# A change to a kernel

A Trainium2 kernel in Tile. Each change is traced through the code before it is run; then its result is given, and at the end why.

## The inputs

From the reference program:

~~~python
D_MODEL = 1024
BATCH = 1
SEQ = 512
DEPTH = 1
CTX_LEN = 256
GRID_W = 64
D_MIX = D_MODEL
D_ATTN = D_MIX // 2
D_CONV = D_MIX - D_ATTN
HEAD_DIM = 64
N_Q_HEADS = D_ATTN // HEAD_DIM
N_KV_HEADS = 2
GROUP = N_Q_HEADS // N_KV_HEADS
ROPE_AXIS_DIM = HEAD_DIM // 2
ROPE_THETA = 10000.0
Q_BLOCK = 128
CONV_WIDTH = 31
CONV_PAD = (CONV_WIDTH - 1) // 2
EPS = 1e-6
Q_LO, Q_HI = 0, D_ATTN
K_LO, K_HI = Q_HI, Q_HI + N_KV_HEADS * HEAD_DIM
V_LO, V_HI = K_HI, K_HI + N_KV_HEADS * HEAD_DIM
ZA_LO, ZA_HI = V_HI, V_HI + D_ATTN
GLU_LO, GLU_HI = ZA_HI, ZA_HI + 2 * D_CONV
ZC_LO, ZC_HI = GLU_HI, GLU_HI + D_CONV
D_IN = ZC_HI
DEPTH_2 = 2
BLOCK_Q = 128
LN_EPS = 1e-5
N_SB_HEADS = D_MODEL // (2 * HEAD_DIM)
N_DSA_HEADS = D_MODEL // (2 * HEAD_DIM)
N_IDX_HEADS = 4
IDX_DIM = 64
DSA_TOPK_MAX = 256
N_DIFF_HEADS = D_MODEL // (2 * HEAD_DIM)
DIFF_DIM = HEAD_DIM
D_FF = ((-(-8 * D_MODEL // 3)) + 255) // 256 * 256
SB_W = N_SB_HEADS * HEAD_DIM
DSA_W = N_DSA_HEADS * HEAD_DIM
def setup_inputs(seed=0):
    out = dict(first_inputs(seed))
    for name, value in second_inputs(seed + 1).items():
        if name != "x":
            out[name + "_2"] = value
    return out
def setup_inputs(seed=0):
    import zlib
    import numpy as np
    out = dict(_drawn_inputs(seed))
    spreads = {}
    factors = {'ctx': 3.462,
     'b_mod': 3.222,
     'norm_w': 3.027,
     'q_norm_w': 8.0,
     'k_norm_w': 8.0,
     'conv_b': 7.337,
     'conv_ln_w': 4.039,
     'conv_ln_b': 8.0,
     'b_pw': 6.151,
     'b_mod_2': 3.605,
     'lam_q1_2': 5.914,
     'lam_k1_2': 4.616,
     'lam_q2_2': 4.326,
     'lam_k2_2': 8.0,
     'subln_g_2': 23.225}
    for name, (base, spread) in spreads.items():
        noise = np.random.default_rng([zlib.crc32(name.encode()), seed]).standard_normal(out[name].shape)
        drawn = base * np.exp(spread * noise) if base else spread * noise
        out[name] = jnp.asarray(drawn.astype(out[name].dtype))
    for name, factor in factors.items():
        out[name] = (out[name] * factor).astype(out[name].dtype)
    return out
~~~

## The kernel

This version passes the check below. Parts that the changes do not touch are left out, as marked.

~~~python
import math
import numpy as np
import concourse.bacc as bacc
import concourse.bass as bass
import concourse.tile as tile
from concourse import mybir
from concourse.bass_utils import run_bass_kernel_spmd
F = mybir.dt.float32
R = mybir.dt.float32r
BF = mybir.dt.bfloat16
I32 = mybir.dt.int32
AF = mybir.ActivationFunctionType
OP = mybir.AluOpType
AX = mybir.AxisListType.X
PSUM = bass.MemoryType.PSUM
P = 128
T = 512
D = 1024
KT = D // P
CTX = 256
DFF = 2816
FT = DFF // P
CW = 31
TOPK = 128
ALPHA = 4.0 ** 0.25
NEG = -1.0e30
TWO_PI = 2.0 * math.pi
VECS = {}
def _vec_layout():
    off = 0
    for name, n in (
        ("norm_w", 8), ("b_mod", 24), ("conv_w", 4 * CW), ("conv_b", 4), ("conv_ln_w", 4), ("conv_ln_b", 4),
        ("b_pw", 4), ("q_norm_w", 1), ("k_norm_w", 1), ("c", 8), ("c_ctx", 8), ("c_2", 8), ("b_mod_2", 96),
        ("ln_mix_g", 16), ("ln_mix_b", 16), ("ln_ffn_g", 16), ("ln_ffn_b", 16), ("subln_g", 1),
        ("lam", 256), ("inv", 1),
    ):
        VECS[name] = (off, n)
        off += n
    return off
NVEC = _vec_layout()
ROPE_PERM = np.concatenate([np.arange(0, 16), np.arange(32, 48), np.arange(16, 32), np.arange(48, 64)])
SHUF = [(i + 16) % 32 for i in range(32)]
class Kern:
    def __init__(self, nc, tc, d, dbg=None):
        self.nc, self.tc, self.d, self.dbg = nc, tc, d, dbg
        self.n = 0
        self.fill = []
    def nm(self, s):
        self.n += 1
        return f"{s}_{self.n}"
    def t(self, tag, bufs, name, dt=F, shape=(P, T)):
        return self.ph.tile(list(shape), dt, tag=tag, bufs=bufs, name=self.nm(name))
    def L(self, name):
        return self.lnp.tile([P, 256], F, tag="l", name=self.nm(name))
    def H(self, name):
        return self.hp.tile([P, T], R, tag="h", name=self.nm(name))
    def S(self, name, n=8):
        return self.sml.tile([P, n], F, tag="S", name=self.nm(name))
    def C(self, name, shape, dt=F):
        return self.cst.tile(list(shape), dt, tag=name, name=name)
    def pg(self, name="g"):
        return self.psg.tile([P, T], F, tag="g", name=self.nm(name))
    def ps(self, name="s"):
        w, n = self.pcfg["s"]
        return self.pph.tile([P, w * T], F, tag="s", bufs=n, name=self.nm(name))
    def pt(self, name="t"):
        return self.pph.tile([P, T], F, tag="t", bufs=self.pcfg["t"], name=self.nm(name))
    def pm(self, name="m"):
        return self.pph.tile([P, T], F, tag="m", bufs=self.pcfg["m"], name=self.nm(name))
    def vec(self, name, i=0, n=1):
        o, _ = VECS[name]
        return self.v[:, o + i:o + i + n]
    def low(self, n=4000):
        return self.tc.high_priority(-n)
    def boost(self, n=3000):
        return self.tc.high_priority(n)
    def tick(self, n=1):
        for _ in range(n):
            if self.fill:
                self.fill.pop(0)()
    def mm(self, out, lhsT, rhs, start, stop):
        self.nc.tensor.matmul(out, lhsT, rhs, start=start, stop=stop, skip_group_check=True)
    def hi(self, out, src, eng="act"):
        if eng == "act":
            self.nc.scalar.copy(out, src)
        else:
            self.nc.vector.tensor_copy(out, src)
    def lo(self, out, src, hi, eng="dve"):
        e = self.nc.vector if eng == "dve" else self.nc.gpsimd
        e.tensor_sub(out, src, hi.bitcast(F))
    def tt(self, out, a, b, op, eng="dve"):
        e = self.nc.vector if eng == "dve" else self.nc.gpsimd
        e.tensor_tensor(out, a, b, op)
    def stt(self, out, a, s, b, op0, op1):
        self.nc.vector.scalar_tensor_tensor(out, a, s, b, op0=op0, op1=op1)
    def ts(self, out, a, s1, s2=None, op0=OP.mult, op1=None, eng="dve"):
        e = self.nc.vector if eng == "dve" else self.nc.gpsimd
        if op1 is None:
            e.tensor_scalar(out, a, s1, None, op0=op0)
        else:
            e.tensor_scalar(out, a, s1, s2, op0=op0, op1=op1)
    def act_(self, out, a, f, bias=0.0, scale=1.0, accum=None):
        kw = {} if accum is None else {"accum_out": accum}
        self.last = self.nc.scalar.activation(out, a, f, bias=bias, scale=scale, **kw)
        return self.last
    def exp_ln_tables(self):
        with self.tc.issue_after(self.last.ins):
            self.nc.scalar.preload_act_table_set("natural_log_exp_and_others")
    def dump(self, name, ap):
        if self.dbg is not None and name in self.dbg:
            self.nc.sync.dma_start(self.dbg[name], ap)
    def load_w(self, src, nel, eh="act", el="pool"):
        raw = self.wraw.tile([P, 1024], F, tag="wr", name=self.nm("wr"))
        self.nc.sync.dma_start(raw[:, :nel], src)
        wh = self.whl.tile([P, 1024], R, tag="wh", name=self.nm("wh"))
        wl = self.whl.tile([P, 1024], R, tag="wl", name=self.nm("wl"))
        with self.boost():
            self.hi(wh[:, :nel], raw[:, :nel], eh)
            self.lo(wl[:, :nel], raw[:, :nel], wh[:, :nel], el)
        return wh, wl
    def gemm(self, out, w, xs, sl, start=True, stop=True):
        wh, wl = w
        nk = len(xs)
        for i, (xh, xl) in enumerate(xs):
            a = slice(i * P, (i + 1) * P)
            self.mm(out, wh[:, a], xh[:, sl], start and i == 0, False)
            self.mm(out, wh[:, a], xl[:, sl], False, False)
            self.mm(out, wl[:, a], xh[:, sl], False, stop and i == nk - 1)
    def gemm_full(self, src, xs, sl, name="g", eh="act", el="pool"):
        p = self.pg(name)
        n = sl.stop - sl.start
        K = len(xs)
        for k0 in range(0, K, 8):
            k1 = min(K, k0 + 8)
            w = self.load_w(src[:, k0 * P:k1 * P], (k1 - k0) * P, eh, el)
            self.gemm(p[:, :n], w, xs[k0:k1], sl, start=k0 == 0, stop=k1 == K)
        self.tick()
        return p
    def gemm_v(self, src, xs, name, put):
        ws = [self.load_w(src[kh], 1024) for kh in range(2)]
        for tp in range(2):
            p = self.pg(name)
            for t in range(2):
                tok = slice((2 * tp + t) * P, (2 * tp + t + 1) * P)
                o = p[:, t * 256:(t + 1) * 256]
                for kh in range(2):
                    wh, wl = ws[kh]
                    for i in range(4):
                        xh, xl = xs[4 * kh + i]
                        b = slice(i * 256, (i + 1) * 256)
                        f, e = kh == 0 and i == 0, kh == 1 and i == 3
                        self.mm(o, xh[:, tok], wh[:, b], f, False)
                        self.mm(o, xl[:, tok], wh[:, b], False, False)
                        self.mm(o, xh[:, tok], wl[:, b], False, e)
            with self.boost():
                put(tp, p)
            self.tick()
    def setup(self):
        nc, d = self.nc, self.d
        self.v = self.C("vec", [P, NVEC])
        nc.sync.dma_start(self.v, d["vec"])
        self.ident = self.C("ident", [P, P])
        nc.sync.dma_start(self.ident, d["ident"])
        self.identb = self.C("identb", [P, P], BF)
        nc.vector.tensor_copy(self.identb, self.ident)
        self.ones = self.C("ones", [P, P])
# ... lines 167 to 220 left out
        self.act_(self.c2, sn, AF.Sin, bias=self.halfpi, scale=-1.0)
    def silu_col(self, cols, st):
        self.nc.vector.memset(st, 0.0)
        for i, c in enumerate(cols):
            self.act_(st[:, :, i], c, AF.Silu)
        return st
    def mod_round(self, src, st, nch, bias, out, raws=(("wm", 2, 1024),)):
# ... lines 228 to 258 left out
        return [(lambda k=k, j2=j2: step(k, j2)) for k in range(KT) for j2 in range(0, nch, 2)] + [end]
    def mods2(self, l, raw):
        m = self.C(f"mod2_{l}", [P, 48])
        rounds = []
# ... lines 263 to 265 left out
            def plus(r=r):
                for i in ((8,), (16,), (32, 40))[r]:
                    self.ts(m[:, i:i + 8], m[:, i:i + 8], 1.0, None, OP.add)
# ... lines 269 to 271 left out
    def rstd(self, out, src, eps, scale, t, newton=True):
        epst = {1e-6: self.eps6, 1e-5: self.eps5}[eps]
        self.act_(t, src, AF.Ln, bias=epst, scale=scale)
        self.act_(out, t, AF.Exp, scale=-0.5)
        if newton:
            self.stt(t, out, -0.5 * scale, out, OP.mult, OP.mult)
            self.stt(t, src, eps / scale, t, OP.add, OP.mult)
            self.stt(out, t, 1.5, out, OP.add, OP.mult)
    def block1(self, x):
        nc, d = self.nc, self.d
        ALL = slice(0, T)
# ... lines 283 to 325 left out
        for i in range(2):
            self.stt(A1[i], m1[i][:, 8:16], 1.0, nw, OP.add, OP.mult)
        def norm_split(src, w, a, b, oh, ol, eng, el):
            t = gt("un")
            if eng == "act":
                self.act_(t[:, :w], src, AF.Identity, bias=b, scale=a)
            else:
                self.ts(t[:, :w], src, a, b, OP.mult, OP.add)
            self.hi(oh, t[:, :w], "dve")
            self.lo(ol, t[:, :w], oh, el)
# ... lines 336 to 350 left out
        gate = m1[0][:, 16:24]
        r2, md = self.mods2(0, [[("qst", 4, T)]] * 3)
        self.fill = self.mod_round(d["w_mod"][:, :, 2048:3072], st, 2, self.vec("b_mod", 16, 8), [gate], [("qst", 4, T)]) + r2[0]
        W = d["w_in1"]
# ... lines 355 to 360 left out
        def head_norm(p, wcol, n, pool=None):
            sq = gt("hsq")
            self.act_(sq[:, :n], p, AF.Square)
            pp = (pool or self.pt)("hss")
            self.mm(pp[:, :n], self.blk, sq[:, :n], True, True)
            rs = gt("hrs")
            self.rstd(rs[:, :n], pp[:, :n], 1e-6, 1.0 / 64, sq[:, :n])
            self.stt(rs[:, :n], p, wcol, rs[:, :n], OP.mult, OP.mult)
            return rs
        KX = [[self.t("kv", 9, "kxh", R), self.t("kv", 9, "kxl", R)] for j in range(2)]
        KC = [self.t("kv", 9, "kc", R) for j in range(2)]
        KC = [[t[:, 0:CTX], t[:, CTX:T]] for t in KC]
        V = [self.t("kv", 9, "V", R) for j in range(3)]
        def vslot(i, j):
            return V[i // 2][:, (i % 2) * 256 + j * 128:(i % 2) * 256 + (j + 1) * 128]
        def put_kv(kn, n, dst):
            for j in range(2):
                a = slice(64 * j, 64 * j + 64)
                o = slice(64 - 64 * j, 128 - 64 * j)
                kh, kl = dst[j]
                self.hi(kh[a], kn[a, :n], "act")
                self.hi(kh[o], kn[a, :n], "dve")
                self.lo(kl[a], kn[a, :n], kh[a], "dve")
                self.lo(kl[o], kn[a, :n], kh[a], "dve")
        def put_v(p, n, i0):
            vs = gt("vs")
            self.act_(vs[:, :n], p, AF.Copy, scale=0.5)
            t = self.pt("vt")
            for i in range(n // P):
                nc.tensor.transpose(t[:, i * P:(i + 1) * P], vs[:, i * P:(i + 1) * P], self.ident)
            for i in range(n // P):
                dst = V[(i0 + i) // 2][:, ((i0 + i) % 2) * 256:((i0 + i) % 2 + 1) * 256].rearrange("p (j h e) -> p j h e", j=2, h=2)
                s = t[:, i * P:(i + 1) * P].rearrange("p (j e) -> p j e", j=2)
                self.hi(dst[:, :, 0, :], s, "act")
                self.lo(dst[:, :, 1, :], s, dst[:, :, 0, :], "dve")
# ... lines 396 to 407 left out
        cat = [None] * 8
        zs = [None] * 4
        gl = [None] * 4
        cv = [None] * 4
        def silu2(p, tag, bufs, name):
            t = self.t(tag, bufs, name)
            self.act_(t, p, AF.Tanh, scale=0.5)
            self.stt(t, t, 1.0, p, OP.add, OP.mult)
            return t
        def glu(i):
            pb = self.gemm_full(W[14 + i], u, ALL, "gb")
            sg = self.t("cvt", 1, "sg")
            with self.boost():
                self.act_(sg, pb, AF.Tanh, scale=0.5)
            pa = self.gemm_full(W[10 + i], u, ALL, "ga")
            gl[i] = self.t("gl", 4, "glu")
            with self.boost():
                self.stt(gl[i], sg, 1.0, pa, OP.add, OP.mult)
# ... lines 426 to 452 left out
        def attend(m):
            oh, ol = self.t("cat", 8, "cath", R), self.t("cat", 8, "catl", R)
            for hh in range(2):
                stq = qst[2 * m + hh]
                j = (2 * m + hh) // 4
                o = None
                for half in range(2):
                    pr = self.attend_probs(stq, half, KX[j], KC[j])
                    pts = []
                    for k2 in range(3):
                        t = self.pt("pt")
                        for kt in (2 * k2, 2 * k2 + 1):
                            for qt in range(2):
                                c = (kt % 2) * 256 + qt * P
                                nc.tensor.transpose(t[:, c:c + P], pr[qt][:, kt * P:(kt + 1) * P], self.ident)
                        ph, pl = self.t("pt", 8, "ph", R), self.t("pt", 8, "pl", R)
                        self.hi(ph, t, "act")
                        self.lo(pl, t, ph, "dve")
                        pts.append((ph, pl))
                    if o is None:
                        o = self.pt("o1")
                    oo = o[:, half * 256:(half + 1) * 256]
                    for kt in range(6):
                        c = slice((kt % 2) * 256, (kt % 2 + 1) * 256)
                        ph, pl = pts[kt // 2]
                        self.mm(oo, vslot(kt, j), ph[:, c], kt == 0, False)
                        self.mm(oo, vslot(kt, j), pl[:, c], False, kt == 5)
                self.head_out(o, hh, oh, ol, zs[m])
            cat[m] = (oh, ol)
        glu(0)
        with self.low():
            conv(0)
        self.tick(8)
        wk = self.load_w(W[4], 1024)
        p = self.pg("kc")
        self.gemm(p[:, :CTX], wk, uc, slice(0, CTX))
        put_kv(head_norm(p[:, :CTX], self.vec("k_norm_w"), CTX), CTX, KC)
        p = self.pg("kx")
        self.gemm(p, wk, u, ALL)
        kr = head_norm(p, self.vec("k_norm_w"), T)
        self.rope(kr, self.c1, self.s1, kr, gt)
        put_kv(kr, T, KX)
        wv = self.load_w(W[5], 1024)
        p = self.pg("vc")
        self.gemm(p[:, :CTX], wv, uc, slice(0, CTX))
        put_v(p[:, :CTX], CTX, 4)
        p = self.pg("vx")
        self.gemm(p, wv, u, ALL)
        put_v(p, T, 0)
        self.tick(100)
        query_gate(0)
        for m in range(4):
            attend(m)
            if m < 3:
                glu(m + 1)
                with self.low():
                    (conv_pool if m + 1 == 2 else conv)(m + 1)
                query_gate(m + 1)
        zc = [silu2(self.gemm_full(W[18 + i], u, ALL, "zc"), "gl", 4, "zcs") for i in range(4)]
        self.tick(100)
        self.fill = r2[1] + r2[2]
        for m in range(KT):
            p = self.pg("ya")
            self.gemm(p, self.load_w(d["w_out"][m][:, 0:512], 512), cat[:4], ALL)
            self.stt(x[m], p, gate[:, m:m + 1], x[m], OP.mult, OP.add)
            self.tick(2)
        with self.boost():
            for sl in (slice(0, 256), slice(256, 512)):
                sm = self.L("lsum")
                for i in range(4):
                    self.ln_sum(sm, cv, i, sl)
                self.ln_core(cv, sl, 1e-6, sm, 512)
            yl = []
            for i in range(4):
                self.ts(cv[i], cv[i], self.vec("conv_ln_w", i), self.vec("conv_ln_b", i), OP.mult, OP.add)
                sl = silu2(cv[i], "gt", 4, "ys")
                h, l = self.t("pt", 8, "yh", R), self.t("pt", 8, "yl", R)
                self.hi(h, sl, "dve")
                self.lo(l, sl, h, "pool")
                yl.append((h, l))
        for i in range(4):
            pw = self.gemm_full(d["w_pw"][i], yl, ALL, "pw")
            y = zc[i]
            self.stt(y, pw, bpw2[:, i:i + 1], y, OP.add, OP.mult)
            h, l = self.t("kv", 9, "cath", R), self.t("kv", 9, "catl", R)
            self.act_(h, y, AF.Copy, scale=0.25)
            self.stt(l, y, 0.25, h.bitcast(F), OP.mult, OP.subtract)
            cat[4 + i] = (h, l)
            self.tick(2)
        return cat, gate, md
    def attend_probs(self, stq, half, kx, kc):
        nc = self.nc
        sc = None
        sx = []
        for qt in range(2):
            qs = stq[:, (2 * half + qt) * P:(2 * half + qt + 1) * P]
            s = self.ps("s1")
            self.mm(s, qs, kx[0], True, False)
            self.mm(s, qs, kx[1], False, True)
            sx.append(s)
        sc = self.ps("s1c")
        for qt in range(2):
            qs = stq[:, (2 * half + qt) * P:(2 * half + qt + 1) * P]
# ... lines 556 to 574 left out
    def rope(self, src, c, s, out, tm):
        sh = tm("sh")
        self.nc.vector.stream_shuffle(sh, src, SHUF)
        self.tt(out, src, c, OP.mult, "pool")
        self.tt(sh, sh, s, OP.mult, "dve")
        self.tt(out, out, sh, OP.add, "pool")
    def rope_psum(self, p, scale, tm):
        out = tm("rp")
        with self.boost():
            self.act_(out, p, AF.Copy, scale=scale)
        self.rope(out, self.c2, self.s2, out, tm)
        return out
    def split_stack(self, src, bufs):
        t1, t2 = self.t("qst", bufs, "qa", R), self.t("qst", bufs, "qb", R)
        self.hi(t1[0:64], src[0:64], "act")
        self.hi(t2[64:128], src[64:128], "act")
        self.lo(t1[64:128], src[0:64], t1[0:64], "dve")
        self.lo(t2[0:64], src[64:128], t2[64:128], "dve")
        return t1, t2
    def softmax(self, s, e, n):
        nc = self.nc
        m = self.S("m")
        nc.vector.tensor_reduce(m[:, 0:1], s, axis=AX, op=OP.max, negate=True)
        self.act_(e[:, :n], s, AF.Exp, bias=m[:, 0:1], accum=m[:, 1:2])
        nc.vector.reciprocal(m[:, 2:3], m[:, 1:2])
        self.ts(e[:, :n], e[:, :n], m[:, 2:3], 1.0, OP.mult, OP.mult, "pool")
        return e
    def head_out(self, o, hh, oh, ol, zs=None):
        nc = self.nc
        a = slice(64 * hh, 64 * hh + 64)
        f = self.t("o", 2, "of")
        b = slice(64 - 64 * hh, 128 - 64 * hh)
        nc.scalar.copy(f[b], o[64:128])
        self.tt(f[a], o[0:64], f[b], OP.add)
        if zs is not None:
            self.tt(f[a], f[a], zs[a], OP.mult, "pool")
        self.hi(oh[a], f[a], "act")
        self.lo(ol[a], f[a], oh[a], "dve")
    def ln_sum(self, sm, r, i, sl):
        if i == 1:
            self.tt(sm, r[0][:, sl], r[1][:, sl], OP.add)
        elif i > 1:
            self.tt(sm, sm, r[i][:, sl], OP.add)
    def ln_core(self, r, sl, eps, sm, n):
        nt = len(r)
        p = self.pt("lmean")
        self.mm(p[:, 0:256], self.nmean[n], sm, True, True)
        q = p[:, 256:512]
        acc = [None, None]
        for i in range(nt):
            self.tt(r[i][:, sl], r[i][:, sl], p[:, 0:256], OP.add)
            sq = self.L("lsq")
            self.act_(sq, r[i][:, sl], AF.Square)
            j = i % 2
            if acc[j] is None:
                acc[j] = sq
            else:
                self.tt(acc[j], acc[j], sq, OP.add)
        for j in range(2):
            self.mm(q, self.ones, acc[j], j == 0, j == 1)
        rs = self.L("lrs")
        self.rstd(rs, q, eps, 1.0 / n, sm)
        for i in range(nt):
            self.tt(r[i][:, sl], r[i][:, sl], rs, OP.mult)
    def hsplit(self, src, a, b, oh, ol, tm, el="pool"):
        h = tm("h")
        self.act_(h, src, AF.Identity, bias=b, scale=a)
        self.hi(oh, h, "dve")
        self.lo(ol, h, oh, el)
    def affine(self, name, g, b, sc, sh):
        a, c = self.C(name + "a", [P, 8]), self.C(name + "c", [P, 8])
        self.tt(a, g, sc, OP.mult)
        self.tt(c, b, sc, OP.mult)
        self.tt(c, c, sh, OP.add)
        return a, c
    def even(self, h):
        nc, d = self.nc, self.d
        ALL = slice(0, T)
        W = d["w_even"]
        gt = lambda n, dt=F: self.t("gt", 5, n, dt)
        kk = self.rope_psum(self.gemm_full(W[12], h, ALL, "kk"), 1.0, gt)
        KD = [self.t("kd", 5, "kdh", R), self.t("kd", 5, "kdl", R)]
        KI = [self.t("kd", 5, "kih", R), self.t("kd", 5, "kil", R)]
        for (kh, kl), a, o in ((KD, slice(0, 64), slice(64, 128)), (KI, slice(64, 128), slice(0, 64))):
# ... lines 659 to 669 left out
        VD = self.t("kd", 5, "vd", R)
# ... lines 671 to 677 left out
        for m in range(2):
            qi += list(self.split_stack(self.rope_psum(self.gemm_full(W[13 + m], h, ALL, "qi"), 0.125, gt), 4))
        mask = [self.m_qk]
        for qt in range(1, 4):
            n = (qt + 1) * P
            acc = self.t("sc", 3, "sc")
            for hh in range(4):
                s = self.ps("ix")
                qs = qi[hh][:, qt * P:(qt + 1) * P]
                self.mm(s[:, :n], qs, KI[0][:, :n], True, False)
                self.mm(s[:, :n], qs, KI[1][:, :n], False, True)
                if hh == 0:
                    self.ts(acc[:, :n], s[:, :n], 0.0, wix[:, qt, hh:hh + 1], OP.max, OP.mult)
                else:
                    rl = self.t("at", 12, "rl")
                    self.act_(rl[:, :n], s[:, :n], AF.Relu)
                    self.stt(acc[:, :n], rl[:, :n], wix[:, qt, hh:hh + 1], acc[:, :n], OP.mult, OP.add)
            with self.low(1500):
                nc.gpsimd.affine_select(acc[:, :n], acc[:, :n], [[-1, n]], OP.is_ge, -3.0e38, base=qt * P, channel_multiplier=1)
                for r in range(TOPK // 8):
                    m8 = self.sml.tile([P, 8], F, tag="m8", name=self.nm("m8"))
# ... lines 699 to 701 left out
                self.ts(mk[:, :n], acc[:, :n], -3.2e38, NEG, OP.is_gt, OP.mult)
            mask.append(mk)
        cat = [None] * 8
        VS = [[None] * 2 for t in range(4)]
        def vsb(c):
            for t in range(4):
                VS[t][c] = self.t("vs", 8, "vsb", R)
            def put(tp, p):
                for t in range(2):
                    dst = VS[2 * tp + t][c].rearrange("p (j h e) -> p j h e", j=4, h=2)
                    s = p[:, t * 256:(t + 1) * 256].rearrange("p (j e) -> p j e", j=4)
                    self.hi(dst[:, :, 0, :], s, "act")
                    self.lo(dst[:, :, 1, :], s, dst[:, :, 0, :], "dve")
            self.gemm_v(d["w_even_v"][c], h, "vsb", put)
        def sbqk(m):
            p = self.gemm_full(W[m], h, ALL, "sq")
            q = gt("sq")
            qh, ql = self.t("sbq", 6, "qh", R), self.t("sbq", 6, "ql", R)
            with self.boost():
                self.act_(q, p, AF.Copy, scale=0.125)
                self.hi(qh, q, "dve")
                self.lo(ql, q, qh, "pool")
            p = self.gemm_full(W[4 + m], h, ALL, "sk")
            kh, kl = self.t("sbq", 6, "kh", R), self.t("sbq", 6, "kl", R)
            with self.boost():
                self.hi(kh, p, "act")
                self.lo(kl, p, kh, "dve")
            return qh, ql, kh, kl
        def sb(m, qk):
            qh, ql, kh, kl = qk
            oh, ol = self.t("cat", 8, "cath", R), self.t("cat", 8, "catl", R)
            at_ = lambda n, dt=F: self.t("at", 12, n, dt)
            zs = []
            for hh in range(2):
                a = slice(64 * hh, 64 * hh + 64)
                al = (self.ps, self.pt)[hh]
                z0, z1, z2 = al("z"), al("z"), al("z")
                at = [(z0, 0, 512, True), (z1, 0, 384, True), (z2, 0, 256, True), (z1, 384, 128, False)]
                for kt in range(4):
                    zz, c0, w, first = at[kt]
                    ks = slice(kt * P, (kt + 1) * P)
                    o = zz[:, c0:c0 + w]
                    self.mm(o, kh[a, ks], qh[a, kt * P:], first, False)
                    self.mm(o, kh[a, ks], ql[a, kt * P:], False, False)
                    self.mm(o, kl[a, ks], qh[a, kt * P:], False, False)
                    self.mm(o[:, 0:P], self.identb, self.m_kq, False, True)
                zs.append(((z0, z1, z2), at))
            spat = [(0, 0), (1, 0), (2, 0), (1, 384)]
            sps = []
            for hh in range(2):
                z, at = zs[hh]
                parts = [(z[0], 512), (z[1], 512), (z[2][:, 0:256], 256)]
                sph, spl = [], []
# ... lines 755 to 797 left out
        def dsaq(m):
            return self.split_stack(self.rope_psum(self.gemm_full(W[8 + m], h, ALL, "dq"), 0.125, gt), 4)
        def dsa(m, st):
            oh, ol = self.t("vs", 8, "cath", R), self.t("vs", 8, "catl", R)
            for hh in range(2):
# ... lines 803 to 821 left out
                o = self.pt("o2")
                for kt, (ph, pl) in enumerate(pts):
                    w = slice(kt * P, T)
                    self.mm(o[:, w], VD[:, kt * P:(kt + 1) * P], ph[:, w], kt == 0, False)
                    self.mm(o[:, w], VD[:, kt * P:(kt + 1) * P], pl[:, w], False, kt == 3)
                self.head_out(o, hh, oh, ol)
            cat[4 + m] = (oh, ol)
        qk = sbqk(0)
        vsb(0)
        for m in range(4):
            sb(m, qk)
            if m == 1:
                vsb(1)
            if m < 3:
                qk = sbqk(m + 1)
        for m in range(4):
            dsa(m, dsaq(m))
        return cat
    def odd(self, h):
        nc, d = self.nc, self.d
        ALL = slice(0, T)
        W = d["w_odd"]
        gt = lambda n, dt=F: self.t("gt", 5, n, dt)
        lam_init = 0.8 - 0.6 * math.exp(-0.3)
        lm = gt("lm")
        lv = self.vec("lam", 0, 256).rearrange("p (i e) -> p i e", i=4)
        s = self.S("lam")
        for i in range(2):
            self.tt(lm[:, 64 * i:64 * i + 64], lv[:, 2 * i, :], lv[:, 2 * i + 1, :], OP.mult)
            nc.vector.tensor_reduce(s[:, i:i + 1], lm[:, 64 * i:64 * i + 64], axis=AX, op=OP.add)
        self.act_(s[:, 2:4], s[:, 0:2], AF.Exp)
        lam = self.C("lamv", [P, 1])
        self.tt(lam, s[:, 2:3], s[:, 3:4], OP.subtract)
        self.ts(lam, lam, lam_init, None, OP.add)
        sg = self.C("sg", [P, 1])
        self.ts(sg, self.vec("subln_g"), 1.0 - lam_init)
        cat = []
        def vdf(c):
            VV = [[self.t("vv", 8, "vh", R), self.t("vv", 8, "vl", R)] for _ in range(2)]
            def put(tp, p):
                self.hi(VV[tp][0], p, "act")
                self.lo(VV[tp][1], p, VV[tp][0], "dve")
            self.gemm_v(d["w_odd_v"][c], h, "vdf", put)
            return VV
        def qkp(hd):
            qk = []
            for i, sc in ((0, 0.125), (8, 1.0)):
                r = self.rope_psum(self.gemm_full(W[i + hd], h, ALL, "fq"), sc, gt)
                a, b = self.t("fqk", 8, "fh", R), self.t("fqk", 8, "fl", R)
                self.hi(a, r, "act")
                self.lo(b, r, a, "dve")
                qk += [a, b]
            return qk
        def attend(hd, qk, VV):
            qh, ql, kh_, kl_ = qk
            ar = []
            for qt in range(4):
                n = (qt + 1) * P
                qs = slice(qt * P, (qt + 1) * P)
                s2 = self.ps("sd")
                for c in range(2):
                    a = slice(64 * c, 64 * c + 64)
                    o = s2[:, c * T:c * T + n]
                    self.mm(o, qh[a, qs], kh_[a, :n], True, False)
                    self.mm(o, qh[a, qs], kl_[a, :n], False, False)
                    self.mm(o, ql[a, qs], kh_[a, :n], False, False)
                    self.mm(o[:, qt * P:], self.identb, self.m_qk, False, True)
                m = self.S("dm")
                nc.vector.tensor_reduce(m[:, 0:2], s2.rearrange("p (c n) -> p c n", c=2)[:, :, :n], axis=AX, op=OP.max, negate=True)
                e0, e1 = self.t("p", 6, "e0"), self.t("p", 6, "e1")
                self.act_(e0[:, :n], s2[:, :n], AF.Exp, bias=m[:, 0:1], accum=m[:, 2:3])
                self.act_(e1[:, :n], s2[:, T:T + n], AF.Exp, bias=m[:, 1:2], accum=m[:, 3:4])
                nc.vector.reciprocal(m[:, 4:6], m[:, 2:4])
                self.tt(m[:, 6:7], m[:, 5:6], lam, OP.mult)
                self.ts(e1[:, :n], e1[:, :n], m[:, 6:7], 1.0, OP.mult, OP.mult, "pool")
                self.stt(e0[:, :n], e0[:, :n], m[:, 4:5], e1[:, :n], OP.mult, OP.subtract)
                ar.append(e0)
            pts = []
            for kt in range(4):
                t = self.pt("pt")
                for qt in range(kt, 4):
                    nc.tensor.transpose(t[:, qt * P:(qt + 1) * P], ar[qt][:, kt * P:(kt + 1) * P], self.ident)
                ph, pl = self.t("pt", 8, "ph", R), self.t("pt", 8, "pl", R)
                w = slice(kt * P, T)
                self.hi(ph[:, w], t[:, w], "act")
                self.lo(pl[:, w], t[:, w], ph[:, w], "dve")
                pts.append((ph, pl))
            o = self.pt("od")
            for kt, (ph, pl) in enumerate(pts):
                w = slice(kt * P, T)
                vb = slice((kt % 2) * 256 + (hd % 2) * P, (kt % 2) * 256 + (hd % 2 + 1) * P)
                vh, vl = VV[kt // 2][0][:, vb], VV[kt // 2][1][:, vb]
                self.mm(o[:, w], vh, ph[:, w], kt == 0, False)
                self.mm(o[:, w], vh, pl[:, w], False, False)
                self.mm(o[:, w], vl, ph[:, w], False, kt == 3)
            sq = self.t("o", 3, "osq")
            self.act_(sq, o, AF.Square)
            pss = self.pt("oss")
            self.mm(pss, self.ones, sq, True, True)
            rs = self.t("o", 3, "ors")
            self.rstd(rs, pss, 1e-5, 1.0 / P, sq, newton=False)
            self.stt(rs, o, sg, rs, OP.mult, OP.mult)
            oh, ol = self.t("cat", 16, "cath", R), self.t("cat", 16, "catl", R)
            self.hi(oh, rs, "act")
            self.lo(ol, rs, oh, "pool")
            cat.append((oh, ol))
        VV = vdf(0)
        qk = qkp(0)
        for hd in range(8):
            V0, q0 = VV, qk
            attend(hd, q0, V0)
            if hd % 2 == 1 and hd < 7:
                VV = vdf((hd + 1) // 2)
            if hd < 7:
                qk = qkp(hd + 1)
        return cat
    def out_ln(self, src, xs, gcol, xa, consume):
        nm = 8
        H = [slice(0, 256), slice(256, 512)]
        split = 2 if len(xs) == 8 else 5
        sm = [self.L("lsum") for _ in H]
        for m in range(split):
            p = self.gemm_full(src[m], xs, slice(0, T), "y")
            self.stt(xa[m], p, gcol[:, m:m + 1], xa[m], OP.mult, OP.add)
            for k in range(2):
                self.ln_sum(sm[k], xa, m, H[k])
        for k, hf in enumerate(H):
            for m in range(split, nm):
                p = self.gemm_full(src[m], xs, hf, "y", el=("dve", "pool")[m % 2])
                self.stt(xa[m][:, hf], p[:, :256], gcol[:, m:m + 1], xa[m][:, hf], OP.mult, OP.add)
                self.ln_sum(sm[k], xa, m, hf)
            self.ln_core(xa, hf, 1e-5, sm[k], D)
            consume(xa, hf)
    def ffn(self, l, h, xa, gf, consume):
        d = self.d
        ALL = slice(0, T)
        a = []
        for m in range(FT):
            pg = self.gemm_full(d["w_gu"][l][2 * m], h, ALL, "fg")
            pu = self.gemm_full(d["w_gu"][l][2 * m + 1], h, ALL, "fu")
            s = self.t("fs", 2, "fs")
            silu = self.act_(s, pg, AF.Silu)
            self.tt(s, pu, s, OP.mult)
            ah, al = self.t("a", 44, "ah", R), self.t("a", 44, "al", R)
            self.hi(ah, s, "act")
            self.lo(al, s, ah, "dve")
            a.append((ah, al))
        self.last = silu
        self.exp_ln_tables()
        self.tick(100)
        self.out_ln(d["w_down"][l], a, gf, xa, consume)
    def build(self, out):
        nc, tc, d = self.nc, self.tc, self.d
        from contextlib import ExitStack, contextmanager
        with ExitStack() as es:
            def pool(name, bufs, **kw):
                return es.enter_context(tc.tile_pool(name=name, bufs=bufs, **kw))
            self.cst = pool("cst", 1)
            xp = pool("xp", 1)
            self.hp = pool("hp", 16)
            self.sml = pool("sml", 8)
            self.lnp = pool("lnp", 8)
            self.wraw = pool("wraw", 3)
            self.whl = pool("whl", 2)
            self.psg = pool("psg", 2, space=PSUM)
            @contextmanager
            def phase(n, **cfg):
                with tc.tile_pool(name=n, bufs=1, reuse_waits="tile") as self.ph:
                    with tc.tile_pool(name=n + "p", bufs=1, space=PSUM, reuse_waits="tile") as self.pph:
                        self.pcfg = cfg
                        yield
            self.setup()
            x = [xp.tile([P, T], F, tag=f"x{k}", name=f"x{k}") for k in range(KT)]
            with phase("b1", s=(1, 3), t=3):
                cat, gate, md0 = self.block1(x)
                for i in range(8):
                    self.dump(f"cat1h{i}", cat[i][0].bitcast(F))
                md = [md0, None]
                h = [(self.H("hh"), self.H("hl")) for _ in range(KT)]
                for m in range(KT):
                    p = self.pg("yc")
                    self.gemm(p, self.load_w(d["w_out"][m][:, 512:1024], 512), cat[4:], slice(0, T))
                    self.stt(x[m], p, gate[:, m:m + 1], x[m], OP.mult, OP.add)
                    self.hsplit(x[m], md0["sc_m"][:, m:m + 1], md0["sh_m"][:, m:m + 1], h[m][0], h[m][1],
                                lambda n: self.t("gt", 4, n), ("dve", "pool")[m % 2])
                    self.dump(f"x1_{m}", x[m])
                    self.dump(f"h0_{m}", h[m][0].bitcast(F))
                    self.ts(x[m], x[m], ALPHA)
                    self.tick(3)
                self.tick(100)
            for l in range(2):
                mm = md[l]
                with phase(f"mix{l}", **(dict(s=(1, 3), t=3) if l == 0 else dict(s=(2, 2), t=2))):
                    if l == 0:
                        self.exp_ln_tables()
                        cat = self.even(h)
                        wo = d["w_out_even"]
                    else:
                        cat = self.odd(h)
                        wo = d["w_out_odd"]
                    for i in range(8):
                        self.dump(f"cat_{l}_{i}", cat[i][0].bitcast(F))
                    gm, bm = self.vec("ln_mix_g", 8 * l, 8), self.vec("ln_mix_b", 8 * l, 8)
                    ha, hc = self.affine(f"mx{l}", gm, bm, mm["sc_f"], mm["sh_f"])
                    ga, ba = self.C(f"gma{l}", [P, 8]), self.C(f"bma{l}", [P, 8])
                    self.ts(ga, gm, ALPHA)
                    self.ts(ba, bm, ALPHA)
                    h = []
                    def consume(r, hf, h=h, ha=ha, hc=hc, ga=ga, ba=ba):
                        if not h:
                            h.extend((self.H("hh"), self.H("hl")) for _ in range(KT))
                        for m in range(KT):
                            self.hsplit(r[m][:, hf], ha[:, m:m + 1], hc[:, m:m + 1], h[m][0][:, hf], h[m][1][:, hf], self.L, ("dve", "pool")[m % 2])
                        for m in range(KT):
                            self.ts(r[m][:, hf], r[m][:, hf], ga[:, m:m + 1], ba[:, m:m + 1], OP.mult, OP.add, "pool")
                    self.out_ln(wo, cat, mm["g_m"], x, consume)
                gf, bf_ = self.vec("ln_ffn_g", 8 * l, 8), self.vec("ln_ffn_b", 8 * l, 8)
                with phase(f"ffn{l}", m=2, t=2):
                    if l == 0:
                        rr, md[1] = self.mods2(1, [[("wm", 2, 1024)]] * 3)
                        self.fill = rr[0] + rr[1] + rr[2]
                        h2 = []
                        def consume2(r, hf):
                            if not h2:
                                h2.extend((self.H("hh"), self.H("hl")) for _ in range(KT))
                            for m in range(KT):
                                self.hsplit(r[m][:, hf], ha2[:, m:m + 1], hc2[:, m:m + 1], h2[m][0][:, hf], h2[m][1][:, hf], self.L, ("dve", "pool")[m % 2])
                            for m in range(KT):
                                self.ts(r[m][:, hf], r[m][:, hf], ga2[:, m:m + 1], ba2[:, m:m + 1], OP.mult, OP.add, "pool")
                        out_ln = self.out_ln
                        def late(*a):
                            nonlocal ha2, hc2
                            self.tick(100)
                            ha2, hc2 = self.affine("ff", gf, bf_, md[1]["sc_m"], md[1]["sh_m"])
                            self.ts(ga2, gf, ALPHA)
                            self.ts(ba2, bf_, ALPHA)
                            out_ln(*a)
                        ha2 = hc2 = None
                        ga2, ba2 = self.C("gfa", [P, 8]), self.C("bfa", [P, 8])
                        self.out_ln = late
                        self.ffn(0, h, x, mm["g_f"], consume2)
                        self.out_ln = out_ln
                        h = h2
                    else:
                        def consume3(r, hf):
                            for m in range(KT):
                                o = self.L("out")
                                self.act_(o, r[m][:, hf], AF.Identity, bias=bf_[:, m:m + 1], scale=gf[:, m:m + 1])
                                nc.sync.dma_start(out[m][:, hf], o)
                        self.ffn(1, h, x, mm["g_f"], consume3)
def _tiles(W, cols, K):
    n = len(cols) // P
    a = W if len(cols) == W.shape[1] and (np.asarray(cols) == np.arange(W.shape[1])).all() else W[:, cols]
    return np.ascontiguousarray(a.reshape(K // P, P, n, P).transpose(2, 1, 0, 3)).reshape(n, P, K)
def _vtiles(W):
    c = W.shape[1] // 256
    return np.ascontiguousarray(W.reshape(2, 4, P, c, 256).transpose(3, 0, 2, 1, 4)).reshape(c, 2, P, 1024)
def _rope_cols(start, heads):
    return np.concatenate([start + 64 * i + ROPE_PERM for i in range(heads)])
def layout(inputs):
# ... lines 1082 to 1084 left out
    vec = {
# ... lines 1086 to 1088 left out
        "b_pw": col(g["b_pw"][0]), "q_norm_w": np.tile(g["q_norm_w"][0], 2)[:, None],
        "k_norm_w": np.tile(g["k_norm_w"][0], 2)[:, None], "c": col(g["c"][0]), "c_ctx": col(g["c_ctx"]),
# ... lines 1091 to 1097 left out
    d_of = np.tile(ROPE_PERM, 2)
# ... lines 1099 to 1120 left out
    a["w_out"] = _tiles(g["w_out"][0], np.arange(1024), D)
# ... lines 1122 to 1127 left out
    a["w_even_v"] = _vtiles(We[:, 1024:1536])
# ... lines 1129 to 1131 left out
    a["w_odd_v"] = _vtiles(Wo[:, 2048:3072])
# ... lines 1133 to 1137 left out
def build_nc(arrays, dbg_names=()):
    nc = bacc.Bacc("TRN2", target_bir_lowering=False, num_devices=1)
    d = {n: nc.dram_tensor(n, v.shape, mybir.dt.from_np(v.dtype), kind="ExternalInput").ap() for n, v in arrays.items()}
    out = nc.dram_tensor("out", (KT, P, T), F, kind="ExternalOutput").ap()
    dbg = {n: nc.dram_tensor("dbg_" + n, (P, T), F, kind="ExternalOutput").ap() for n in dbg_names}
    with tile.TileContext(nc, schedule_with_timeline_sim=True) as tc:
        Kern(nc, tc, d, dbg).build(out)
    return nc
def kernel(**inputs):
    arrays = layout(inputs)
    nc = build_nc(arrays)
    r = run_bass_kernel_spmd(nc, [arrays], core_ids=[0])
    o = np.asarray(r.results[0]["out"]).reshape(D, T)
    return np.ascontiguousarray(o.T).reshape(1, T, D)
~~~

## The check

Each version is built for the chip and then run in the instruction-level simulator with its race detector on. The run must end, and the outputs must be finite and agree with the reference within bounds. A version can fail by a data race, a semaphore race, a deadlock, NaN or inf, wrong values, a read of memory that it has not written, or a refusal by the build. The simulator fills memory that was never written with NaN and refuses most reads of bytes that still belong to an earlier tile. Tile gives a tile its slot at its first write; tiles of one tag take their slots in the order in which the code first writes them, while other ready work may be reordered; a deadlock over slots is found when the kernel is built.

## Change 1, to the kernel above

~~~diff
--- before.py
+++ after.py
@@ -40,6 +40,12 @@
 NVEC = _vec_layout()
 ROPE_PERM = np.concatenate([np.arange(0, 16), np.arange(32, 48), np.arange(16, 32), np.arange(48, 64)])
 SHUF = [(i + 16) % 32 for i in range(32)]
+class Weight:
+    def __init__(self, w, hs, ls):
+        self.w, self.hs, self.ls = w, hs, ls
+    def hl(self, a, n):
+        i, o = divmod(a, self.w)
+        return self.hs[i][:, o:o + n], self.ls[i][:, o:o + n]
 class Kern:
     def __init__(self, nc, tc, d, dbg=None):
         self.nc, self.tc, self.d, self.dbg = nc, tc, d, dbg
@@ -109,23 +115,32 @@
     def dump(self, name, ap):
         if self.dbg is not None and name in self.dbg:
             self.nc.sync.dma_start(self.dbg[name], ap)
-    def load_w(self, src, nel, eh="act", el="pool"):
+    def load_w(self, src, nel, eh="act", el="pool", keep=None):
         raw = self.wraw.tile([P, 1024], F, tag="wr", name=self.nm("wr"))
         self.nc.sync.dma_start(raw[:, :nel], src)
-        wh = self.whl.tile([P, 1024], R, tag="wh", name=self.nm("wh"))
-        wl = self.whl.tile([P, 1024], R, tag="wl", name=self.nm("wl"))
+        if keep is None:
+            wh = self.whl.tile([P, 1024], R, tag="wh", name=self.nm("wh"))
+            wl = self.whl.tile([P, 1024], R, tag="wl", name=self.nm("wl"))
+            w = Weight(1024, [wh[:, :nel]], [wl[:, :nel]])
+        else:
+            tag, bufs = keep
+            w = Weight(512, [], [])
+            for o in range(0, nel, 512):
+                w.hs.append(self.t(tag, bufs, "kh", R))
+                w.ls.append(self.t(tag, bufs, "kl", R))
         with self.boost():
-            self.hi(wh[:, :nel], raw[:, :nel], eh)
-            self.lo(wl[:, :nel], raw[:, :nel], wh[:, :nel], el)
-        return wh, wl
+            for i, (h, l) in enumerate(zip(w.hs, w.ls)):
+                r = raw[:, i * w.w:min(nel, (i + 1) * w.w)]
+                self.hi(h, r, eh)
+                self.lo(l, r, h, el)
+        return w
     def gemm(self, out, w, xs, sl, start=True, stop=True):
-        wh, wl = w
         nk = len(xs)
         for i, (xh, xl) in enumerate(xs):
-            a = slice(i * P, (i + 1) * P)
-            self.mm(out, wh[:, a], xh[:, sl], start and i == 0, False)
-            self.mm(out, wh[:, a], xl[:, sl], False, False)
-            self.mm(out, wl[:, a], xh[:, sl], False, stop and i == nk - 1)
+            wh, wl = w.hl(i * P, P)
+            self.mm(out, wh, xh[:, sl], start and i == 0, False)
+            self.mm(out, wh, xl[:, sl], False, False)
+            self.mm(out, wl, xh[:, sl], False, stop and i == nk - 1)
     def gemm_full(self, src, xs, sl, name="g", eh="act", el="pool"):
         p = self.pg(name)
         n = sl.stop - sl.start
@@ -136,22 +151,22 @@
             self.gemm(p[:, :n], w, xs[k0:k1], sl, start=k0 == 0, stop=k1 == K)
         self.tick()
         return p
-    def gemm_v(self, src, xs, name, put):
-        ws = [self.load_w(src[kh], 1024) for kh in range(2)]
-        for tp in range(2):
+    def load_v(self, src, keep=None):
+        return [self.load_w(src[kh], 1024, keep=keep) for kh in range(2)]
+    def gemm_v(self, ws, xs, name, put, halves=(0, 1)):
+        for tp in halves:
             p = self.pg(name)
             for t in range(2):
                 tok = slice((2 * tp + t) * P, (2 * tp + t + 1) * P)
                 o = p[:, t * 256:(t + 1) * 256]
                 for kh in range(2):
-                    wh, wl = ws[kh]
                     for i in range(4):
+                        wh, wl = ws[kh].hl(i * 256, 256)
                         xh, xl = xs[4 * kh + i]
-                        b = slice(i * 256, (i + 1) * 256)
                         f, e = kh == 0 and i == 0, kh == 1 and i == 3
-                        self.mm(o, xh[:, tok], wh[:, b], f, False)
-                        self.mm(o, xl[:, tok], wh[:, b], False, False)
-                        self.mm(o, xh[:, tok], wl[:, b], False, e)
+                        self.mm(o, xh[:, tok], wh, f, False)
+                        self.mm(o, xl[:, tok], wh, False, False)
+                        self.mm(o, xh[:, tok], wl, False, e)
             with self.boost():
                 put(tp, p)
             self.tick()
@@ -511,11 +526,7 @@
         zc = [silu2(self.gemm_full(W[18 + i], u, ALL, "zc"), "gl", 4, "zcs") for i in range(4)]
         self.tick(100)
         self.fill = r2[1] + r2[2]
-        for m in range(KT):
-            p = self.pg("ya")
-            self.gemm(p, self.load_w(d["w_out"][m][:, 0:512], 512), cat[:4], ALL)
-            self.stt(x[m], p, gate[:, m:m + 1], x[m], OP.mult, OP.add)
-            self.tick(2)
+        self.out_half(d["w_out"], cat, gate, x, 0)
         with self.boost():
             for sl in (slice(0, 256), slice(256, 512)):
                 sm = self.L("lsum")
@@ -712,7 +723,7 @@
                     s = p[:, t * 256:(t + 1) * 256].rearrange("p (j e) -> p j e", j=4)
                     self.hi(dst[:, :, 0, :], s, "act")
                     self.lo(dst[:, :, 1, :], s, dst[:, :, 0, :], "dve")
-            self.gemm_v(d["w_even_v"][c], h, "vsb", put)
+            self.gemm_v(self.load_v(d["w_even_v"][c]), h, "vsb", put)
         def sbqk(m):
             p = self.gemm_full(W[m], h, ALL, "sq")
             q = gt("sq")
@@ -856,13 +867,14 @@
         sg = self.C("sg", [P, 1])
         self.ts(sg, self.vec("subln_g"), 1.0 - lam_init)
         cat = []
-        def vdf(c):
+        def vdf(c, keep=None):
             VV = [[self.t("vv", 8, "vh", R), self.t("vv", 8, "vl", R)] for _ in range(2)]
             def put(tp, p):
                 self.hi(VV[tp][0], p, "act")
                 self.lo(VV[tp][1], p, VV[tp][0], "dve")
-            self.gemm_v(d["w_odd_v"][c], h, "vdf", put)
-            return VV
+            ws = self.load_v(d["w_odd_v"][c], keep)
+            todo = [lambda hf=hf: self.gemm_v(ws, h, "vdf", put, (hf,)) for hf in range(2)]
+            return VV, todo
         def qkp(hd):
             qk = []
             for i, sc in ((0, 0.125), (8, 1.0)):
@@ -925,48 +937,85 @@
             self.hi(oh, rs, "act")
             self.lo(ol, rs, oh, "pool")
             cat.append((oh, ol))
-        VV = vdf(0)
+        (VV, a), (V1, b) = vdf(0, ("cat", 16)), vdf(1, ("cat", 16))
+        for f in (a[0], b[0], a[1], b[1]):
+            f()
         qk = qkp(0)
         for hd in range(8):
             V0, q0 = VV, qk
             attend(hd, q0, V0)
-            if hd % 2 == 1 and hd < 7:
-                VV = vdf((hd + 1) // 2)
+            if hd == 1:
+                VV = V1
+            elif hd % 2 == 1 and hd < 7:
+                VV, a = vdf((hd + 1) // 2)
+                for f in a:
+                    f()
             if hd < 7:
                 qk = qkp(hd + 1)
         return cat
+    HALVES = [slice(0, 256), slice(256, 512)]
     def out_ln(self, src, xs, gcol, xa, consume):
         nm = 8
-        H = [slice(0, 256), slice(256, 512)]
-        split = 2 if len(xs) == 8 else 5
-        sm = [self.L("lsum") for _ in H]
+        split = 5
+        sm = [self.L("lsum") for _ in self.HALVES]
         for m in range(split):
             p = self.gemm_full(src[m], xs, slice(0, T), "y")
             self.stt(xa[m], p, gcol[:, m:m + 1], xa[m], OP.mult, OP.add)
             for k in range(2):
-                self.ln_sum(sm[k], xa, m, H[k])
-        for k, hf in enumerate(H):
+                self.ln_sum(sm[k], xa, m, self.HALVES[k])
+        for k, hf in enumerate(self.HALVES):
             for m in range(split, nm):
                 p = self.gemm_full(src[m], xs, hf, "y", el=("dve", "pool")[m % 2])
                 self.stt(xa[m][:, hf], p[:, :256], gcol[:, m:m + 1], xa[m][:, hf], OP.mult, OP.add)
                 self.ln_sum(sm[k], xa, m, hf)
             self.ln_core(xa, hf, 1e-5, sm[k], D)
             consume(xa, hf)
+    def out_half(self, src, xs, gcol, xa, k0):
+        for m in range(8):
+            p = self.pg("ya")
+            self.gemm(p, self.load_w(src[m][:, k0 * P:(k0 + 4) * P], 512), xs[k0:k0 + 4], slice(0, T))
+            self.stt(xa[m], p, gcol[:, m:m + 1], xa[m], OP.mult, OP.add)
+            self.tick(2)
+    def out_half_ln(self, src, xs, gcol, xa, k0, keep, consume):
+        ws = []
+        for k, hf in enumerate(self.HALVES):
+            sm = self.L("lsum")
+            for m in range(8):
+                if k == 0:
+                    ws.append(self.load_w(src[m][:, k0 * P:(k0 + 4) * P], 512, el=("dve", "pool")[m % 2], keep=keep[m]))
+                p = self.pg("yb")
+                self.gemm(p[:, :256], ws[m], xs[k0:k0 + 4], hf)
+                self.stt(xa[m][:, hf], p[:, :256], gcol[:, m:m + 1], xa[m][:, hf], OP.mult, OP.add)
+                self.ln_sum(sm, xa, m, hf)
+            self.ln_core(xa, hf, 1e-5, sm, D)
+            consume(xa, hf)
     def ffn(self, l, h, xa, gf, consume):
         d = self.d
         ALL = slice(0, T)
         a = []
-        for m in range(FT):
+        def unit(pg, pu, n, ah, al):
+            s = self.t("fs", 2, "fs")[:, :n]
+            self.silu = self.act_(s, pg[:, :n], AF.Silu)
+            self.tt(s, pu[:, :n], s, OP.mult)
+            self.hi(ah, s, "act")
+            self.lo(al, s, ah, "dve")
+        J = 4
+        ws = [[self.load_w(d["w_gu"][l][2 * m + i], 1024, el=("dve", "pool")[i], keep=("a", 44)) for i in range(2)] for m in range(J)]
+        a = [(self.t("a", 44, "ah", R), self.t("a", 44, "al", R)) for m in range(J)]
+        for hf in self.HALVES:
+            for m in range(J):
+                ps = []
+                for i in range(2):
+                    p = self.pg(("fg", "fu")[i])
+                    self.gemm(p[:, :256], ws[m][i], h, hf)
+                    ps.append(p)
+                unit(ps[0], ps[1], 256, a[m][0][:, hf], a[m][1][:, hf])
+        for m in range(J, FT):
             pg = self.gemm_full(d["w_gu"][l][2 * m], h, ALL, "fg")
             pu = self.gemm_full(d["w_gu"][l][2 * m + 1], h, ALL, "fu")
-            s = self.t("fs", 2, "fs")
-            silu = self.act_(s, pg, AF.Silu)
-            self.tt(s, pu, s, OP.mult)
-            ah, al = self.t("a", 44, "ah", R), self.t("a", 44, "al", R)
-            self.hi(ah, s, "act")
-            self.lo(al, s, ah, "dve")
-            a.append((ah, al))
-        self.last = silu
+            a.append((self.t("a", 44, "ah", R), self.t("a", 44, "al", R)))
+            unit(pg, pu, T, a[m][0], a[m][1])
+        self.last = self.silu
         self.exp_ln_tables()
         self.tick(100)
         self.out_ln(d["w_down"][l], a, gf, xa, consume)
@@ -1034,7 +1083,8 @@
                             self.hsplit(r[m][:, hf], ha[:, m:m + 1], hc[:, m:m + 1], h[m][0][:, hf], h[m][1][:, hf], self.L, ("dve", "pool")[m % 2])
                         for m in range(KT):
                             self.ts(r[m][:, hf], r[m][:, hf], ga[:, m:m + 1], ba[:, m:m + 1], OP.mult, OP.add, "pool")
-                    self.out_ln(wo, cat, mm["g_m"], x, consume)
+                    self.out_half(wo, cat, mm["g_m"], x, 0)
+                    self.out_half_ln(wo, cat, mm["g_m"], x, 4, [("at", 12)] * 6 + [("sbq", 6)] * 2 if l == 0 else [("fqk", 8), ("vv", 8)] * 4, consume)
                 gf, bf_ = self.vec("ln_ffn_g", 8 * l, 8), self.vec("ln_ffn_b", 8 * l, 8)
                 with phase(f"ffn{l}", m=2, t=2):
                     if l == 0:
~~~

### Trace

1. The hunks in order.
 - `Weight` is a new holder of h/l tile lists with `hl(a, n)`.
 - `load_w` gains `keep` and either uses `wh`/`wl` or takes 512-wide tiles from a phase tag. `gemm` uses `hl`.
 - `gemm_v` takes loaded weights and `halves`. `load_v` is new.
 - block1's "ya" loop becomes `out_half`.
 - `vsb` calls `load_v`. `vdf` returns tiles plus two deferred calls, and its weights may sit in tag `cat`.
 - The start of `odd` runs `vdf(0)` and `vdf(1)` interleaved.
 - `out_ln` has a fixed `split = 5`. `out_half` and `out_half_ln` are new.
 - `ffn` runs four units by halves, with weights in tag `a`.
 - `build` calls the two half functions for the mixers, with kept weights in `at`/`sbq` or `fqk`/`vv`.

2. `Weight.hl`. Without `keep`, `w` is 1024 and `hs` is `[wh[:, :nel]]`. In `gemm`, i=0 gives columns 0..128 and i=7 gives 896..1024, always index 0. With `keep`, `w` is 512: `divmod(3*128, 512)` is (0, 384), i=4 gives (1, 0), i=7 gives (1, 384). In `gemm_v`, `hl(i*256, 256)` gives (0,0), (0,256), (1,0), (1,256). No slice crosses 512, and the columns match the old `b` slices.

3. Writers of the kept tiles. The loop takes `r = raw[:, i*512:min(nel, (i+1)*512)]`. For nel=1024 it makes two pairs, for nel=512 one. Every r is exactly 512 wide, so each tile is filled completely by `hi`, then `lo`. For the default path, i=0 takes `raw[:, 0:nel]` as before, including the 768-column tail of `w_down` (22 tiles: 8, 8, 6). No unwritten column is read: six tiles read 0..768.

4. Could another caller still unpack a tuple? The printed callers pass the result, directly or as `wk`, `wv`, `ws` and `w`, to `gemm` or `gemm_v`. Some lines of `even` and `block1` are left out and may call `load_w`; nothing printed shows an unpack, so this stays unjudged.

5. `out_half` in block1: `src[m][:, 0:512]`, `xs[0:4]`, same `stt`, same `tick(2)`, same PSUM tag `g`. `cat[:4]` is filled by `attend` and the None entries are not touched. Identical work.

6. `vdf` closures. `ws` and `VV` are locals of each call, and `hf=hf` binds the half. `gemm_v(..., (hf,))` calls `put(hf, p)`, which writes `VV[hf]`. The order a[0], b[0], a[1], b[1] writes all four pairs before `attend` reads them. Tag `vv` needs 4 + 4 = 8 of 8.

7. Tag `cat` in `odd`: each `load_w` of 1024 makes 4 tiles, `load_v` makes 8, and two calls make 16 of 16. The heads then write 16 output tiles. Does one of these hold up a weight release? The weight readers are the four deferred calls, which depend on `h` alone and come before head 0. Each slot frees without any head output, so no cycle forms. At the end 16 outputs occupy 16 slots.

8. Which V serves which head? Heads 0,1 use VV(0). After hd=1, `VV = V1` (c=1) serves 2,3. After hd=3, `vdf(2)` serves 4,5, and after hd=5, `vdf(3)` serves 6,7. At hd=3 the new 4 tiles take the slots of c=0, last read at head 1. The old mapping `(hd+1)//2` is kept.

9. Kept weights of the mixers. For l=0, six times ("at",12) is 12 tiles and two times ("sbq",6) is 4 of 6. For l=1, four times `fqk` is 8 of 8 and four times `vv` is 8 of 8. All 16 stay live through half 1. Do they wait for something that needs them? The printed earlier `at` and `sbq` tiles are intermediates of `sb` and `rl`; the operands in `cat[4:]` live in `vs` (l=0) or `cat` (l=1). The `dsa` lines are partly left out, but its printed outputs use `vs`. `fqk` and `vv` are last read by head 7. All are free once the cat tiles exist. Bufs per tag agree with the other uses.

10. `out_half_ln` arithmetic. The first pass adds K-tiles 0..3 to `xa[m]` for all tokens; the second adds `src[m][:, 512:1024]` with `xs[4:8]` for one half. The sum is the same as the full GEMM, scaled by `gcol` twice linearly. In half 0, m=0 adds nothing to `sm`; m=1 writes `r0 + r1`, both final by then; m=7 ends it. `ln_core` and `consume` touch only that half, so half 1 of `xa` is still the raw residual when its `stt` runs. `ws` is filled at k=0 and reused at k=1. The keep expression parses as (6+2 list) if l == 0 else (8 list): eight entries.

11. Tag `l`, 8 buffers: `sm`, at most a few `lsq`, `lrs`, then `consume`'s `h` tiles. The second `sm` is first written after half 0's tiles in code order, and those free without it. Fewer are live than when two sums were held.

12. FFN tag `a`, 44 buffers. Weights: 8 loads × 4 = 32. Outputs of four units: 8, total 40. m=4,5 bring 44. From m=6 on slots must come from weights: 18 units need 36 = 4 free + 32 released. The final 44 outputs fill 44 slots. The weights' last readers are the half-1 matmuls, which need `h` and the two `g` banks only. A `g` bank is released by `unit`, which writes `a` tiles that already have slots (33..40). No cycle.

13. `unit` in halves: `s` is `[:, :n]` of a fresh `fs`, written by Silu on 256 columns, read on the same 256. `a[m][0][:, hf]` gets both halves before `out_ln` reads all 512. PSUM: `fg` and `fu` are two of two banks, each opened with start=True on its own bank and closed by stop, so by the Trainium skill's has_written rule no other open group is cleared. The PSUM reads are on ScalarE and VectorE, and `lo` on pool reads only SBUF tiles, so GpSimd does not meet PSUM.

14. Does `h` half 1 get read early? The first `gemm` with hf 0 reads columns 0..256 written by `consume` of half 0; the half-1 reads follow the half-1 writes in code, and the dependencies follow these tile accesses. The phase change only makes `a` tiles wait for overlapping mixer tiles, whose readers precede them.

15. Ticks: the four units no longer tick, leaving 36 from the FFN loop, then `tick(100)`, and again in `late`. The exact length of `mods2` rounds is partly left out; from the printed list shape (8 × nch/2 + 1 each) three rounds are tens of steps, so 136+ drains cover them before `md[1]` is read.

16. Activation tables: `self.last = self.silu` is the silu of m=21, as before. Silu of half 0 may now sit near Ln/Exp of half 1; the Trainium skill says the compiler's pass puts a load before each activation that needs one, so that costs time only.

17. Space: no tag gains buffers or width, so the pools keep their size.

18. Weighing: slots, indices, closures and accumulation all close. The riskiest new access is the FFN's 32 weight tiles sharing tag `a`; the count 8 + 36 = 44, with release depending only on `h`, closes it. Left-out callers of `load_w` are the remaining doubt. The forecast is a pass.

Verdict before the run: it passes the check (chance of passing: 88 in 100).

### Result

The version passed the check.

## Why change 1 passed

A near version deadlocked:

~~~text
DeadlockException: Deadlock detected!
Tile kh_1549_6671 (needed by I-6673, InstTensorCopy from kernel.py::91) is waiting for a slot of tag 'sbq' of pool 'mix0' (bufs=6); all of that tag's slots are held by kh_1525_6545, kh_1533_6587, kh_1541_6629, kl_1526_6546, kl_1534_6588, kl_1542_6630.
Tile wr_1623_7033 (needed by I-7034, InstDMACopy from kernel.py::120) is waiting for a slot of tag 'wr' of pool 'wraw' (bufs=3); all of that tag's slots are held by wr_1548_6669, wr_1613_7013, wr_1618_7023.
If the tiles on a line above must be live at the same time, raise bufs= for their tag or give some of them another tag.
  line 1198, in kernel: nc = build_nc(arrays)
[cut]
~~~

From that version to this one:

~~~diff
--- before.py
+++ after.py
@@ -983,5 +983,5 @@
             for m in range(8):
                 if k == 0:
-                    ws.append(self.load_w(src[m][:, k0 * P:(k0 + 4) * P], 512, el=("dve", "pool")[m % 2], keep=keep[m % 2]))
+                    ws.append(self.load_w(src[m][:, k0 * P:(k0 + 4) * P], 512, el=("dve", "pool")[m % 2], keep=keep[m]))
                 p = self.pg("yb")
                 self.gemm(p[:, :256], ws[m], xs[k0:k0 + 4], hf)
@@ -1085,5 +1085,5 @@
                             self.ts(r[m][:, hf], r[m][:, hf], ga[:, m:m + 1], ba[:, m:m + 1], OP.mult, OP.add, "pool")
                     self.out_half(wo, cat, mm["g_m"], x, 0)
-                    self.out_half_ln(wo, cat, mm["g_m"], x, 4, (("at", 12), ("sbq", 6)) if l == 0 else (("fqk", 8), ("vv", 8)), consume)
+                    self.out_half_ln(wo, cat, mm["g_m"], x, 4, [("at", 12)] * 6 + [("sbq", 6)] * 2 if l == 0 else [("fqk", 8), ("vv", 8)] * 4, consume)
                 gf, bf_ = self.vec("ln_ffn_g", 8 * l, 8), self.vec("ln_ffn_b", 8 * l, 8)
                 with phase(f"ffn{l}", m=2, t=2):
~~~

The place that could most easily break is the set of weights that `out_half_ln` keeps. They are loaded only under `if k == 0` and read again as `ws[m]` for the second half. With `nel` 512, each load makes one pair, so eight loads hold 16 tiles until their half-1 matmuls.

For `l == 0` the line `[("at", 12)] * 6 + [("sbq", 6)] * 2`, indexed by `keep[m]`, puts 12 tiles in 12 slots of `at` and 4 in 6 slots of `sbq`. For `l == 1` the four loads per tag fill 8 of 8 in `fqk` and in `vv`.

The near version used `keep[m % 2]` with `(("at", 12), ("sbq", 6))`. The odd m (1, 3, 5, 7) asked `sbq` for 8 tiles and the even m asked `at` for 8. The message shows this: `kh_1549_6671` waits for tag `sbq`, whose six slots are held by three kh/kl pairs. These are likely m = 1, 3, 5, with m = 7 waiting.

Their release needs half-1 matmuls. Those write later `g` tiles, which come behind m = 7's half-0 tile in code order, and that tile needs the missing weights. The `wr` line likely follows from this. The rule comes from the stated Tile slot order and from the message: tiles of one tag that are live together may not exceed its bufs.

The trace in hindsight. Step 9 decided it: "12 tiles", "4 of 6" and "8 of 8" recount correctly, and this is the place where the near version broke.

Two statements in step 12 are false. "From m=6 on ... 18 units need 36" is wrong: m = 6..21 is 16 units and 32 tiles; 18 units and 36 tiles belong to m = 4..21. "already have slots (33..40)" is wrong: a slot comes at the first write, and those eight find room because 32 + 8 = 40 is within 44.

Step 18 ranked tag `a` as riskiest, whereas the near run shows `sbq` as the tight tag.

Steps 4, 9 and 15 leaned partly on left-out lines (`load_w` callers, `dsa`, the `mods2` rounds). The pass settles those doubts for the simulator; a chip is not run.

To carry over. When weights are kept across two passes in tags borrowed from an earlier stage, count per tag how many tiles the chosen index sends there while all are live, and compare it with that tag's bufs.
